# A change to a kernel

A Trainium2 kernel in Tile. Each change is traced through the code before it is run; then its result is given, and at the end why.

## The inputs

From the reference program:

~~~python
D_MODEL = 2048
BATCH = 1
SEQ = 256
DEPTH = 1
DEC_BATCH = 8
DEC_SEQ = 1
PAST_LEN = 2048
PAGE_SIZE = 128
POOL_WIDTH = D_MODEL // 4
POOL_WINDOWS = (2, 4, 8, 16)
POOL_GROUPS = len(POOL_WINDOWS)
POOL_GROUP_DIM = POOL_WIDTH // POOL_GROUPS
POOL_BUF = max(POOL_WINDOWS) - 1
LRU_WIDTH = D_MODEL // 2
LRU_BLOCKS = 8
LRU_BLOCK_DIM = LRU_WIDTH // LRU_BLOCKS
LRU_CONV = 4
LRU_C = 8.0
CONF_WIDTH = D_MODEL // 4
CONF_CONV = 31
D_FF = 4 * D_MODEL
N_BRANCH = 3
IN_COLS = POOL_WIDTH + 2 * LRU_WIDTH + 2 * CONF_WIDTH
EPS = 1e-6
kernel_name = "hybrid_pool_rglru_conformer_step"
~~~

The reference program's inputs, by name, type and shape:

~~~text
x_prompt: float32 [1, 256, 2048]
x_sample: float32 [8, 1, 2048]
state_pool: float32 [1, 8, 15, 512]
state_lru_conv: float32 [1, 8, 3, 1024]
state_lru_h: float32 [1, 8, 1024]
state_conf_conv: float32 [1, 8, 30, 512]
g_mix: float32 [1, 2048]
w_in: float32 [1, 2048, 3584]
w_pool_grp: float32 [1, 4, 128, 128]
pool_scale: float32 [1, 512]
w_pool_br: float32 [1, 512, 2048]
w_lru_conv: float32 [1, 4, 1024]
b_lru_conv: float32 [1, 1024]
w_lru_a: float32 [1, 8, 128, 128]
b_lru_a: float32 [1, 1024]
w_lru_x: float32 [1, 8, 128, 128]
b_lru_x: float32 [1, 1024]
lru_lambda: float32 [1, 1024]
w_lru_br: float32 [1, 1024, 2048]
w_conf_conv: float32 [1, 31, 512]
b_conf_conv: float32 [1, 512]
g_conf: float32 [1, 512]
b_conf: float32 [1, 512]
w_conf_br: float32 [1, 512, 2048]
w_gate: float32 [1, 2048, 6144]
b_gate: float32 [1, 6144]
w_out: float32 [1, 2048, 2048]
g_mlp: float32 [1, 2048]
w_up: float32 [1, 2048, 8192]
w_down: float32 [1, 8192, 2048]
g_final: float32 [2048]
~~~

## The kernel

This version passes the check below.

~~~python
from contextlib import ExitStack
import numpy as np
import concourse.bass as bass
import concourse.tile as tile
from concourse import mybir
from concourse._compat import with_exitstack
F32 = mybir.dt.float32
F32R = mybir.dt.float32r
AF = mybir.ActivationFunctionType
ALU = mybir.AluOpType
AX = mybir.AxisListType
P = 128
D = 2048
TP = 256
TS = 8
N = TP + TS
KD = D // P
EPS = 1e-6
GELU_C = 1.5957691216057308
GELU_K = 0.044715
_PARAMS = [("g_mix", 16), ("pool_scale", 4), ("w_lru_conv", 32), ("b_lru_conv", 8), ("b_lru_a", 8),
           ("b_lru_x", 8), ("lru_lambda", 8), ("w_conf_conv", 124), ("b_conf_conv", 4), ("g_conf", 4),
           ("b_conf", 4), ("b_gate", 48), ("g_mlp", 16), ("g_final", 16), ("count", 16)]
PCOL, _at = {}, 0
for _n, _c in _PARAMS:
    PCOL[_n] = (_at, _at + _c)
    _at += _c
NPAR = _at
S_POOL, S_LC, S_CC, S_H = 0, 512, 768, 1760
S_IN = 1824
O_POOL, O_LC, O_CC, O_H = 1824, 1884, 1908, 2028
S_OUT = 2036
CH = 1024
NRAW = 6
NHI = 3
TAPS = 14
AHEAD = 2
def weight_plan():
    plan = []
    def dense(name, k, m):
        plan.append(("dense", name, k, m))
    for m in (1, 2, 6, 5):
        dense("w_in", 16, m)
    plan.append(("lru", None, 0, 0))
    for m in (0, 3, 4):
        dense("w_in", 16, m)
    for g in (0, 1):
        for br in range(3):
            dense("w_gate", 16, br * 4 + g)
            if (g, br) == (0, 0):
                plan.append(("grp", None, 0, 0))
    for g in range(4):
        if g >= 2:
            for br in range(3):
                dense("w_gate", 16, br * 4 + g)
        dense("w_pool_br", 4, g)
        dense("w_lru_br", 8, g)
        dense("w_conf_br", 4, g)
    for m in range(4):
        dense("w_out", 16, m)
    for q in range(4):
        for m in range(4):
            dense("w_up", 16, q * 4 + m)
        for m in range(4):
            plan.append(("dense", "w_down", (q * 16, 16), m))
    return plan
@with_exitstack
def hybrid_step(ctx: ExitStack, tc: tile.TileContext, x_in, par_in, st_in, wall, y_out, st_out):
    nc = tc.nc
    cpool = ctx.enter_context(tc.tile_pool(name="cpool", bufs=1))
    psum = ctx.enter_context(tc.tile_pool(name="psum", bufs=8, space=bass.MemoryType.PSUM))
    ctx.enter_context(tc.manual_schedule())
    def f(ap):
        return ap.bitcast(F32)
    raw = cpool.tile([P, NRAW, CH], F32, name="raw")
    whi = cpool.tile([P, NHI, CH], F32R, name="whi")
    wlo = cpool.tile([P, NHI, CH], F32R, name="wlo")
    X = cpool.tile([P, KD, N], F32, name="X")
    A = cpool.tile([P, 32, N], F32R, name="A")
    B = [cpool.tile([P, 8, N], F32, name=f"tmp{i}", tag=f"B{i}") for i in range(4)]
    L = cpool.tile([P, 16, N], F32R, name="L")
    qtmp = cpool.tile([P, 16 * N], F32, name="qtmp", tag="Q")
    G = cpool.tile([P, 24, N], F32, name="G")
    par = cpool.tile([P, NPAR], F32, name="par")
    st = cpool.tile([P, S_OUT], F32, name="st")
    vext = cpool.tile([P, 4, 30 + TP], F32, name="vext")
    pext = cpool.tile([P, 4, 15 + TP], F32, name="pext")
    rstd = cpool.tile([P, N], F32, name="rstd")
    ones = cpool.tile([P, P], F32, name="ones")
    eps = cpool.tile([P, 1], F32, name="eps")
    sp = cpool.tile([P, 8], F32, name="sp")
    def pv(name, i=None, n=1):
        a, b = PCOL[name]
        return par[:, a:b] if i is None else par[:, a + i:a + i + n]
    def acc():
        return psum.tile([P, 512], F32, name="acc", tag="acc")
    Gf = G.rearrange("p a n -> p (a n)")
    done = set()
    plan = weight_plan()
    chunks = []
    for gi, (kind, name, k, m) in enumerate(plan):
        if kind == "dense":
            n = (k[1] if isinstance(k, tuple) else k) // 2
            chunks += [(gi, c, n) for c in range(n)]
        elif kind == "lru":
            chunks += [(gi, 0, 2), (gi, 1, 2)]
        else:
            chunks += [(gi, 0, 1), None]
    n_pairs = len(chunks) // 2
    def dma_pair(p):
        s = (2 * p) % NRAW
        if p >= n_pairs:
            return
        if p == 0:
            for j in range(4):
                nc.sync.dma_start(raw[:, s + j // 2, (j % 2) * 512:(j % 2 + 1) * 512],
                                  wall[p, :, j * 512:(j + 1) * 512])
                nc.sync.dma_start(X[:, 2 * j:2 * j + 2, :], x_in[:, 2 * j:2 * j + 2, :])
        elif chunks[2 * p + 1] is None:
            nc.sync.dma_start(raw[:, s, :512], wall[p, :, :512])
        else:
            nc.sync.dma_start(raw[:, s:s + 2, :], wall[p].rearrange("p (a c) -> p a c", a=2))
    def split(j):
        if j >= len(chunks) or chunks[j] is None:
            return
        r, h, lo = raw[:, j % NRAW, :], whi[:, j % NHI, :], wlo[:, j % NHI, :]
        size = 512 if j < 2 else CH
        end = 512 if plan[chunks[j][0]][0] == "grp" else CH
        for a in range(0, end, size):
            s = slice(a, min(end, a + size))
            nc.scalar.copy(h[:, s], r[:, s])
            nc.vector.tensor_tensor(lo[:, s], r[:, s], f(h[:, s]), op=ALU.subtract)
    def mm3(ps, whi_t, wlo_t, xh, xl, first, last):
        nc.tensor.matmul(ps[:, :N], whi_t, xh, start=first, stop=False)
        nc.tensor.matmul(ps[:, :N], whi_t, xl, start=False, stop=False)
        nc.tensor.matmul(ps[:, :N], wlo_t, xh, start=False, stop=last)
    queues = {"pool": [], "lru": [], "conf": [], "conf2": []}
    ready_at = dict.fromkeys(queues, 0)
    credit = {"act": 0.0, "dve": 0.0, "pool": 0.0}
    income = {"act": 1.5, "dve": 1.4, "pool": 2.6}
    now = [0]
    delayed = []
    def stage(q, eng, cost, fns, gap=1):
        queues[q].append([eng, cost, list(fns), gap])
    def need(q, flag):
        queues[q].append(flag)
    def mark(q, flag):
        stage(q, "none", 0.0, [lambda: done.add(flag)], 0)
    def later(n, fn):
        delayed.append((now[0] + n, fn))
    def run_bg():
        for item in [d for d in delayed if d[0] <= now[0]]:
            delayed.remove(item)
            item[1]()
        for e in credit:
            credit[e] = min(credit[e] + income[e], income[e])
        for q in ("pool", "conf", "conf2", "lru") if "b_term" in done else ("pool", "lru", "conf", "conf2"):
            todo = queues[q]
            while todo and ready_at[q] <= now[0]:
                if isinstance(todo[0], str):
                    if todo[0] not in done:
                        break
                    todo.pop(0)
                    continue
                eng, cost, fns, gap = todo[0]
                if eng != "none" and credit[eng] <= 0:
                    break
                fns.pop(0)()
                if eng != "none":
                    credit[eng] -= cost
                if not fns:
                    todo.pop(0)
                    ready_at[q] = now[0] + gap
    def spend(**kw):
        for e, c in kw.items():
            credit[e] -= c
    def inverse_root(dst, ps, scale, t):
        nc.scalar.activation(dst, ps, AF.Sqrt, bias=eps, scale=scale)
        nc.vector.reciprocal(dst, dst)
        nc.vector.tensor_scalar(t, ps, scale, EPS, op0=ALU.mult, op1=ALU.add)
        nc.vector.tensor_tensor(t, t, dst, op=ALU.mult)
        nc.vector.tensor_tensor(t, t, dst, op=ALU.mult)
        nc.vector.tensor_scalar(t, t, -0.5, 1.5, op0=ALU.mult, op1=ALU.add)
        nc.vector.tensor_tensor(dst, dst, t, op=ALU.mult)
    def rms_close(total):
        ps = acc()
        nc.tensor.matmul(ps[:, :N], ones, total, start=True, stop=True)
        inverse_root(rstd, ps[:, :N], 1.0, G[:, 19, :])
    def split_scaled(hi, lo, x, g):
        nc.scalar.activation(hi, x, AF.Copy, scale=g)
        nc.vector.scalar_tensor_tensor(lo, x, g, f(hi), op0=ALU.mult, op1=ALU.subtract)
    def split_plain(hi, lo, x):
        nc.scalar.copy(hi, x)
        nc.vector.tensor_tensor(lo, x, f(hi), op=ALU.subtract)
    nc.scalar.dma_start(par[:, :16], par_in[:, :16])
    dma_pair(0)
    nc.vector.memset(ones, 1.0 / D)
    nc.vector.memset(eps, EPS)
    dma_pair(1)
    nc.sync.dma_start(X[:, 8:12, :], x_in[:, 8:12, :])
    dma_pair(2)
    nc.sync.dma_start(X[:, 12:16, :], x_in[:, 12:16, :])
    nc.gpsimd.dma_start(par[:, 16:], par_in[:, 16:])
    nc.gpsimd.dma_start(st[:, :S_IN], st_in)
    el = B[0].rearrange("p a n -> p (a n)")[:, :8 * (TP + 3)].rearrange("p (a n) -> p a n", a=8)
    nc.gpsimd.memset(el[:, :, 0:3], 0.0)
    nc.gpsimd.memset(vext[:, :, 0:30], 0.0)
    nc.gpsimd.memset(pext[:, :, 0:15], 0.0)
    sq_tot = G[:, 20, :]
    def x_tile(k):
        split_scaled(A[:, k, :], A[:, 16 + k, :], X[:, k, :], pv("g_mix", k))
        t = sq_tot if k == 0 else G[:, 21 + k % 3, :]
        if k % 2:
            nc.scalar.activation(t, X[:, k, :], AF.Square)
        else:
            nc.gpsimd.tensor_tensor(t, X[:, k, :], X[:, k, :], op=ALU.mult)
        if k:
            nc.gpsimd.tensor_tensor(sq_tot, sq_tot, t, op=ALU.add)
    def softplus():
        sc = G[:, 17, :]
        t0, t1, t2, w = (sc[:, 8 * i:8 * i + 8] for i in range(4))
        lam = pv("lru_lambda")
        nc.scalar.activation(t0, lam, AF.Abs)
        nc.scalar.activation(w, t0, AF.Exp, scale=-1.0)
        nc.vector.tensor_scalar(t0, w, 2.0, None, op0=ALU.add)
        nc.vector.reciprocal(t1, t0)
        nc.vector.tensor_tensor(t0, w, t1, op=ALU.mult)
        nc.vector.tensor_tensor(t1, t0, t0, op=ALU.mult)
        terms = 10
        nc.vector.memset(t2, 2.0 / (2 * terms + 1))
        for i in range(terms - 1, -1, -1):
            nc.vector.tensor_tensor(t2, t2, t1, op=ALU.mult)
            nc.vector.tensor_scalar(t2, t2, 2.0 / (2 * i + 1), None, op0=ALU.add)
        nc.vector.tensor_tensor(t2, t2, t0, op=ALU.mult)
        nc.vector.tensor_scalar(t0, lam, -1.0, 0.0, op0=ALU.mult, op1=ALU.max)
        nc.vector.tensor_tensor(t2, t2, t0, op=ALU.add)
        nc.vector.tensor_scalar(sp, t2, 4.0, None, op0=ALU.mult)
    st_lc = st[:, S_LC:S_LC + 256].rearrange("p (c b k) -> p c b k", c=8, b=8)
    st_cc = st[:, S_CC:S_CC + 992].rearrange("p (c b k) -> p c b k", c=4, b=8)
    st_po = st[:, S_POOL:S_POOL + 512].rearrange("p (c b k) -> p c b k", c=4, b=8)
    st_h = st[:, S_H:S_H + 64].rearrange("p (c b) -> p c b", c=8)
    XC = G[:, 0:8, :]
    W = 15 + TP
    H, GEL, RA, TM = B
    def two(c):
        return slice(2 * c, 2 * c + 2)
    def lru_x_evac(ct, ps):
        nc.vector.tensor_tensor(el[:, ct, 3:], ps[:, :TP], rstd[:, :TP], op=ALU.mult)
        nc.vector.tensor_tensor(st_lc[:, ct, :, 3], ps[:, TP:N], rstd[:, TP:], op=ALU.mult)
        spend(dve=0.5)
    def lru_conv(cts):
        w0 = PCOL["w_lru_conv"][0]
        def first(ct):
            w = w0 + 4 * ct + 3
            nc.scalar.activation(XC[:, ct, :TP], el[:, ct, 3:], AF.Identity, bias=pv("b_lru_conv", ct),
                                 scale=par[:, w:w + 1])
        def tap(ct, k):
            w = w0 + 4 * ct + k
            nc.vector.scalar_tensor_tensor(XC[:, ct, :TP], el[:, ct, k:k + TP], par[:, w:w + 1], XC[:, ct, :TP],
                                           op0=ALU.mult, op1=ALU.add)
        stage("lru", "act", 0.4, [lambda ct=ct: first(ct) for ct in cts])
        stage("lru", "dve", 0.34, [lambda ct=ct, k=k: tap(ct, k) for ct in cts for k in range(3)], 0)
    def lru_conv_sample():
        tmp = Gf[:, 8 * N:8 * N + 256].rearrange("p (c b k) -> p c b k", c=8, b=8)
        xs = XC[:, :, TP:N]
        def products():
            wb = pv("w_lru_conv").rearrange("p (c k) -> p c k", c=8)[:, :, None, :].to_broadcast([P, 8, 8, 4])
            nc.gpsimd.tensor_tensor(tmp, st_lc, wb, op=ALU.mult)
            nc.gpsimd.tensor_copy(st[:, O_LC:O_LC + 24].rearrange("p (c k) -> p c k", c=8), el[:, :, TP:TP + 3])
        def sums():
            nc.vector.tensor_reduce(xs, tmp, op=ALU.add, axis=AX.X)
            nc.vector.tensor_tensor(xs, xs, pv("b_lru_conv")[:, :, None].to_broadcast([P, 8, 8]), op=ALU.add)
        stage("lru", "pool", 1.0, [products])
        stage("lru", "dve", 0.5, [sums])
    def stage_split(q, n, hi, lo, x, gap=1):
        stage(q, "act", 0.55, [lambda i=i: nc.scalar.copy(hi(i), x(i)) for i in range(n)])
        stage(q, "dve", 0.62, [lambda i=i: nc.vector.tensor_tensor(lo(i), x(i), f(hi(i)), op=ALU.subtract)
                               for i in range(n)], gap)
    def lo_two(t, at=8):
        return lambda c: t[:, at + 2 * c:at + 2 * c + 2, :]
    def hi_two(t):
        return lambda c: t[:, 2 * c:2 * c + 2, :]
    def lru_gate_mm(ct, c, j):
        hi, lo = whi[:, c % NHI, :], wlo[:, c % NHI, :]
        out = []
        for t in range(2):
            s = slice((2 * j + t) * P, (2 * j + t + 1) * P)
            ps = acc()
            mm3(ps, hi[:, s], lo[:, s], L[:, ct, :], L[:, 8 + ct, :], True, True)
            out.append(ps)
        nc.scalar.activation(RA[:, ct, :], out[0][:, :N], AF.Sigmoid, bias=pv("b_lru_a", ct))
        nc.scalar.activation(TM[:, ct, :], out[1][:, :N], AF.Sigmoid, bias=pv("b_lru_x", ct))
        nc.gpsimd.tensor_tensor(XC[:, ct, :], XC[:, ct, :], TM[:, ct, :], op=ALU.mult)
        spend(act=0.8, pool=0.7)
    def lru_tail():
        def tanh(ct):
            nc.scalar.activation(TM[:, ct, :], RA[:, ct, :], AF.Tanh, scale=sp[:, ct:ct + 1])
        def root(c):
            nc.scalar.activation(TM[:, two(c), :], TM[:, two(c), :], AF.Sqrt, scale=4.0)
        def a_of(c):
            nc.vector.tensor_scalar(RA[:, two(c), :], RA[:, two(c), :], 2.0, -1.0, op0=ALU.mult, op1=ALU.add)
        def times(c, t):
            nc.gpsimd.tensor_tensor(TM[:, two(c), :], TM[:, two(c), :], t[:, two(c), :], op=ALU.mult)
        def scan(ct):
            nc.vector.tensor_tensor_scan(H[:, ct, :TP], RA[:, ct, :TP], TM[:, ct, :TP], 0.0,
                                         op0=ALU.mult, op1=ALU.add)
        def sample():
            hs = H[:, :, TP:N]
            nc.gpsimd.tensor_tensor(hs, RA[:, :, TP:N], st_h, op=ALU.mult)
            nc.gpsimd.tensor_tensor(hs, hs, TM[:, :, TP:N], op=ALU.add)
            nc.gpsimd.tensor_copy(st_h, hs)
            nc.gpsimd.tensor_copy(st[:, O_H:O_H + 8], H[:, :, TP - 1])
        stage("lru", "act", 0.4, [lambda ct=ct: tanh(ct) for ct in range(8)])
        stage("lru", "pool", 0.1, [lambda: nc.gpsimd.memset(TM[:, :, 0:1], 1.0)])
        stage("lru", "act", 0.55, [lambda c=c: nc.scalar.activation(RA[:, two(c), :], TM[:, two(c), :], AF.Copy, bias=1.0)
                                   for c in range(4)], 0)
        stage("lru", "act", 0.55, [lambda c=c: root(c) for c in range(4)], 0)
        stage("lru", "dve", 1.7, [lambda ct=ct: nc.vector.reciprocal(RA[:, ct, :], RA[:, ct, :]) for ct in range(8)])
        stage("lru", "pool", 1.26, [lambda c=c: times(c, RA) for c in range(4)])
        stage("lru", "pool", 1.26, [lambda c=c: times(c, XC) for c in range(4)], 0)
        mark("lru", "b_term")
        stage("lru", "dve", 0.35, [lambda c=c: a_of(c) for c in range(4)])
        stage("lru", "dve", 0.6, [lambda ct=ct: scan(ct) for ct in range(8)])
        stage("lru", "pool", 1.0, [sample])
    def gel_evac(ct, ps):
        nc.vector.tensor_tensor(GEL[:, ct, :], ps[:, :N], rstd, op=ALU.mult)
        spend(dve=0.4)
    def gelu(c0):
        cs = (c0, c0 + 1)
        def times(c, dst, t):
            nc.gpsimd.tensor_tensor(dst[:, two(c), :], dst[:, two(c), :], t[:, two(c), :], op=ALU.mult)
        def act(c, src, func, **kw):
            nc.scalar.activation(RA[:, two(c), :], src[:, two(c), :], func, **kw)
        stage("lru", "act", 0.55, [lambda c=c: act(c, GEL, AF.Square) for c in cs], 0)
        stage("lru", "act", 0.55, [lambda c=c: act(c, RA, AF.Copy, bias=1.0, scale=GELU_K) for c in cs])
        stage("lru", "pool", 1.26, [lambda c=c: times(c, RA, GEL) for c in cs])
        stage("lru", "act", 0.55, [lambda c=c: act(c, RA, AF.Sigmoid, scale=GELU_C) for c in cs])
        stage("lru", "pool", 1.26, [lambda c=c: times(c, GEL, RA) for c in cs])
        stage("lru", "pool", 1.26, [lambda c=c: times(c, GEL, H) for c in cs])
        mark("lru", ("gelu", c0))
    CT = G[:, 12:16, :]
    SG = G[:, 16:20, :]
    VC = G[:, 20:24, :]
    def cb_evac(ct, ps):
        nc.vector.tensor_tensor(SG[:, ct, :], ps[:, :N], rstd, op=ALU.mult)
        spend(dve=0.4)
        def rest():
            nc.scalar.activation(SG[:, ct, :], SG[:, ct, :], AF.Sigmoid)
            nc.gpsimd.tensor_tensor(SG[:, ct, :], SG[:, ct, :], rstd, op=ALU.mult)
            spend(act=0.4, pool=0.7)
        later(1 + ct // 2, rest)
    def ca_evac(ct, ps):
        nc.vector.tensor_tensor(vext[:, ct, 30:], ps[:, :TP], SG[:, ct, :TP], op=ALU.mult)
        nc.vector.tensor_tensor(st_cc[:, ct, :, 30], ps[:, TP:N], SG[:, ct, TP:], op=ALU.mult)
        spend(dve=0.5)
    def conf():
        wc = PCOL["w_conf_conv"][0]
        g4 = range(4)
        def start(ct):
            nc.scalar.activation(VC[:, ct, :TP], vext[:, ct, 30:], AF.Identity, bias=pv("b_conf_conv", ct),
                                 scale=par[:, wc + 31 * ct + 30:wc + 31 * ct + 31])
        def tap(ct, k):
            w = wc + 31 * ct + k
            nc.vector.scalar_tensor_tensor(VC[:, ct, :TP], vext[:, ct, k:k + TP], par[:, w:w + 1], VC[:, ct, :TP],
                                           op0=ALU.mult, op1=ALU.add)
        def product(ct, k, dst):
            w = wc + 31 * ct + k
            nc.scalar.activation(dst[:, ct, :TP], vext[:, ct, k:k + TP], AF.Copy, scale=par[:, w:w + 1])
        def gather(dst, src, ct):
            nc.gpsimd.tensor_tensor(dst[:, ct, :TP], dst[:, ct, :TP], src[:, ct, :TP], op=ALU.add)
        tmp = qtmp[:, 7 * W:7 * W + 992].rearrange("p (c b k) -> p c b k", c=4, b=8)
        vs = VC[:, :, TP:N]
        def products():
            wb = pv("w_conf_conv").rearrange("p (c k) -> p c k", c=4)[:, :, None, :].to_broadcast([P, 4, 8, 31])
            nc.gpsimd.tensor_tensor(tmp, st_cc, wb, op=ALU.mult)
            nc.gpsimd.tensor_copy(st[:, O_CC:O_CC + 120].rearrange("p (c k) -> p c k", c=4), vext[:, :, TP:TP + 30])
        def sums():
            nc.vector.tensor_reduce(vs, tmp, op=ALU.add, axis=AX.X)
            nc.vector.tensor_tensor(vs, vs, pv("b_conf_conv")[:, :, None].to_broadcast([P, 4, 8]), op=ALU.add)
        def total(src):
            nc.gpsimd.tensor_tensor(CT[:, 0:2, :], src[:, 0:2, :], src[:, 2:4, :], op=ALU.add)
            nc.gpsimd.tensor_tensor(CT[:, 0, :], CT[:, 0, :], CT[:, 1, :], op=ALU.add)
        kept = []
        def ones_mm():
            kept.append(acc())
            nc.tensor.matmul(kept[-1][:, :N], ones, CT[:, 0, :], start=True, stop=True)
        def wide(i):
            return CT[:, i, None, :].to_broadcast([P, 2, N])
        def act(ct):
            nc.scalar.activation(SG[:, ct, :], VC[:, ct, :], AF.Sigmoid, bias=pv("b_conf", ct), scale=pv("g_conf", ct))
        def affine(ct):
            nc.vector.tensor_scalar(VC[:, ct, :], VC[:, ct, :], pv("g_conf", ct), pv("b_conf", ct),
                                    op0=ALU.mult, op1=ALU.add)
        def mul(ct):
            nc.gpsimd.tensor_tensor(VC[:, ct, :], VC[:, ct, :], SG[:, ct, :], op=ALU.mult)
        q = "conf"
        stage(q, "pool", 2.6, [products])
        stage(q, "act", 0.4, [lambda ct=ct: start(ct) for ct in g4])
        stage(q, "dve", 1.3, [sums])
        mark(q, "conf rows")
        stage(q, "dve", 0.34, [lambda ct=ct, k=k: tap(ct, k) for ct in g4 for k in range(TAPS)])
        for k in range(TAPS, 30):
            dst = SG if k == TAPS else CT
            stage("conf2", "act", 0.4, [lambda ct=ct, k=k, d=dst: product(ct, k, d) for ct in g4])
            if k > TAPS:
                stage("conf2", "pool", 0.7, [lambda ct=ct: gather(SG, CT, ct) for ct in g4], 0)
        mark("conf2", "conf2")
        need(q, "conf2")
        stage(q, "pool", 0.7, [lambda ct=ct: gather(VC, SG, ct) for ct in g4], 0)
        stage(q, "pool", 2.0, [lambda: total(VC)], 2)
        stage(q, "none", 0.0, [ones_mm])
        stage(q, "act", 0.4, [lambda: nc.scalar.activation(CT[:, 2, :], kept[0][:, :N], AF.Copy, scale=4.0)])
        stage(q, "dve", 0.62, [lambda c=c: nc.vector.tensor_tensor(VC[:, two(c), :], VC[:, two(c), :], wide(2),
                                                                   op=ALU.subtract) for c in range(2)])
        stage(q, "act", 0.55, [lambda c=c: nc.scalar.activation(SG[:, two(c), :], VC[:, two(c), :], AF.Square)
                               for c in range(2)])
        stage(q, "pool", 2.0, [lambda: total(SG)], 2)
        stage(q, "none", 0.0, [ones_mm])
        stage(q, "dve", 3.4, [lambda: inverse_root(CT[:, 3, :], kept[1][:, :N], 4.0, CT[:, 1, :])])
        stage(q, "dve", 0.62, [lambda c=c: nc.vector.tensor_tensor(VC[:, two(c), :], VC[:, two(c), :], wide(3),
                                                                   op=ALU.mult) for c in range(2)])
        mark(q, "normed")
        stage(q, "act", 0.45, [lambda ct=ct: act(ct) for ct in g4])
        stage(q, "dve", 0.3, [lambda ct=ct: affine(ct) for ct in g4])
        stage(q, "pool", 0.7, [lambda ct=ct: mul(ct) for ct in g4])
        mark(q, "swished")
        stage_split(q, 2, lambda c: Q(slice(4 + 2 * c, 6 + 2 * c)), lambda c: Q(slice(12 + 2 * c, 14 + 2 * c)),
                    lambda c: VC[:, 2 * c:2 * c + 2, :])
        mark(q, "conf")
    def pool_evac(gi, ps):
        nc.vector.tensor_tensor(pext[:, gi, 15:], ps[:, :TP], rstd[:, :TP], op=ALU.mult)
        nc.vector.tensor_tensor(st_po[:, gi, :, 15], ps[:, TP:N], rstd[:, TP:], op=ALU.mult)
        spend(dve=0.5)
    Sa = qtmp[:, 0:4 * W].rearrange("p (g n) -> p g n", g=4)
    Sb = qtmp[:, 4 * W:7 * W].rearrange("p (g n) -> p g n", g=3)
    DU = G[:, 8:12, :]
    q_at = []
    def Q(s):
        if not q_at:
            q_at.append(cpool.tile([P, 16, N], F32R, name="Q", tag="Q"))
        return q_at[0][:, s, :]
    def pooling():
        def part(i, g0):
            return (pext, Sa, Sb, Sa, Sb)[i][:, g0 - (i in (2, 4)):, :]
        def add(i):
            lo = 1 << i
            dst, src = part(i + 1, i), part(i, i)
            nc.gpsimd.tensor_tensor(dst[:, :, 2 * lo - 1:], src[:, :, 2 * lo - 1:], src[:, :, lo - 1:W - lo],
                                    op=ALU.add)
        def rows():
            nc.gpsimd.tensor_copy(st[:, O_POOL:O_POOL + 60].rearrange("p (c k) -> p c k", c=4),
                                  pext[:, :, TP:TP + 15])
        def diff(gi):
            w = 2 << gi
            s = part(gi + 1, gi)[:, 0, 15:]
            d = DU[:, gi, :]
            u = pext[:, gi, 15:]
            nc.vector.scalar_tensor_tensor(d[:, 16:TP], s[:, 16:], 1.0 / w, u[:, 16:], op0=ALU.mult, op1=ALU.subtract)
            nc.vector.scalar_tensor_tensor(s[:, :16], pv("count"), 1.0 / w, s[:, :16], op0=ALU.max, op1=ALU.mult)
            nc.vector.tensor_tensor(d[:, :16], s[:, :16], u[:, :16], op=ALU.subtract)
            us = st_po[:, gi, :, 15]
            nc.vector.tensor_reduce(d[:, TP:N], st_po[:, gi, :, 16 - w:], op=ALU.add, axis=AX.X)
            nc.vector.scalar_tensor_tensor(d[:, TP:N], d[:, TP:N], 1.0 / w, us, op0=ALU.mult, op1=ALU.subtract)
        stage("pool", "pool", 2.0, [lambda i=i: add(i) for i in range(4)])
        stage("pool", "pool", 0.3, [rows], 0)
        stage("pool", "dve", 0.8, [lambda gi=gi: diff(gi) for gi in range(4)])
        stage_split("pool", 2, lambda c: Q(slice(2 * c, 2 * c + 2)), lambda c: Q(slice(8 + 2 * c, 10 + 2 * c)), lambda c: DU[:, 2 * c:2 * c + 2, :])
        mark("pool", "pool")
    def grp_mm(c):
        assert {"pool", "conf rows"} <= done
        hi, lo = whi[:, c % NHI, :], wlo[:, c % NHI, :]
        for gi in range(4):
            s = slice(gi * P, (gi + 1) * P)
            ps = acc()
            mm3(ps, hi[:, s], lo[:, s], Q(gi), Q(8 + gi), True, True)
            nc.scalar.activation(DU[:, gi, :], ps[:, :N], AF.Copy, scale=pv("pool_scale", gi))
        stage_split("pool", 2, lambda c: Q(slice(2 * c, 2 * c + 2)), lambda c: Q(slice(8 + 2 * c, 10 + 2 * c)), lambda c: DU[:, 2 * c:2 * c + 2, :])
        mark("pool", "grp")
    M = []
    def bpart(k):
        return M[k // 8][:, k % 8, :], M[2 + k // 8][:, k % 8, :]
    def gate_evac(br, g, m, ps):
        assert "b_term" in done and ("grp" in done or (g, br) in ((0, 0), (0, 1)))
        assert g == 0 or {0: "normed", 1: "swished", 2: "conf"}[br] in done
        t = G[:, (g % 2) * 12 + br * 4 + m, :]
        nc.vector.tensor_tensor(t, ps[:, :N], rstd, op=ALU.mult)
        def rest():
            nc.scalar.activation(t, t, AF.Sigmoid, bias=pv("b_gate", br * 16 + g * 4 + m))
            spend(act=0.45)
        spend(dve=0.4)
        later(1 + m // 2, rest)
    def branch_evac(br, g, m, ps):
        assert {"grp", "lru", "conf"} <= done
        t = G[:, (g % 2) * 12 + br * 4 + m, :]
        k = g * 4 + m
        nc.vector.tensor_tensor(t, ps[:, :N], t, op=ALU.mult)
        spend(dve=0.4)
        if br:
            nc.gpsimd.tensor_tensor(t, t, G[:, (g % 2) * 12 + br * 4 - 4 + m, :], op=ALU.add)
            spend(pool=0.7)
        if br == 2:
            if not M:
                M.extend(cpool.tile([P, 8, N], F32R, name=f"mrg{i}", tag=f"B{i}") for i in range(4))
            hi, lo = bpart(k)
            later_split(hi, lo, t, 1)
    def later_split(hi, lo, x, n):
        def one():
            nc.scalar.copy(hi, x)
            spend(act=0.4)
        def other():
            nc.vector.tensor_tensor(lo, x, f(hi), op=ALU.subtract)
            spend(dve=0.35)
        later(n, one)
        later(n + 1, other)
    sq2 = G[:, 20, :]
    def out_evac(m, ps):
        nc.vector.tensor_tensor(X[:, m, :], X[:, m, :], ps[:, :N], op=ALU.add)
        spend(dve=0.4)
        def one():
            nc.scalar.activation(A[:, m, :], X[:, m, :], AF.Copy, scale=pv("g_mlp", m))
            square_add(m)
            spend(act=0.8)
        def other():
            nc.vector.scalar_tensor_tensor(A[:, 16 + m, :], X[:, m, :], pv("g_mlp", m), f(A[:, m, :]),
                                           op0=ALU.mult, op1=ALU.subtract)
            spend(dve=0.35)
        later(m % 4 // 2, one)
        later(m % 4 // 2 + 1, other)
        if m == KD - 1:
            later(4, lambda: rms_close(sq2))
    def square_add(m):
        t = sq2 if m == 0 else G[:, 21 + m % 3, :]
        nc.scalar.activation(t, X[:, m, :], AF.Square)
        if m:
            nc.gpsimd.tensor_tensor(sq2, sq2, t, op=ALU.add)
    def hid(q, k):
        if q % 2 == 0:
            return bpart(k)
        return L[:, k, :], Q(k)
    def up_evac(q, m, ps):
        hi, lo = hid(q, m)
        t = G[:, m % 8, :]
        nc.vector.scalar_tensor_tensor(t, ps[:, :N], 0.0, rstd, op0=ALU.max, op1=ALU.mult)
        spend(dve=0.4)
        def one():
            nc.scalar.activation(t, t, AF.Square)
            nc.scalar.copy(hi, t)
            spend(act=0.8)
        def other():
            nc.vector.tensor_tensor(lo, t, f(hi), op=ALU.subtract)
            spend(dve=0.35)
        later(1 + m % 4 // 2, one)
        later(2 + m % 4 // 2, other)
    def down_evac(q, m, ps):
        nc.vector.tensor_tensor(X[:, m, :], X[:, m, :], ps[:, :N], op=ALU.add)
        spend(dve=0.4)
        if q == 3:
            def rest():
                square_add(m)
                nc.scalar.activation(X[:, m, :], X[:, m, :], AF.Copy, scale=pv("g_final", m))
            later(0, rest)
    def group(gi):
        kind, name, k, m = plan[gi]
        if name == "w_in":
            def rhs(i):
                return A[:, i, :], A[:, 16 + i, :]
            fn = {0: pool_evac, 1: lru_x_evac, 2: lambda c, p: lru_x_evac(4 + c, p), 3: gel_evac,
                  4: lambda c, p: gel_evac(4 + c, p), 5: ca_evac, 6: cb_evac}[m]
            return rhs, fn
        if name == "w_gate":
            return (lambda i: (A[:, i, :], A[:, 16 + i, :])), (lambda c, p: gate_evac(m // 4, m % 4, c, p))
        if name == "w_pool_br":
            return (lambda i: (Q(i), Q(8 + i))), (lambda c, p: branch_evac(0, m, c, p))
        if name == "w_lru_br":
            return (lambda i: (L[:, i, :], L[:, 8 + i, :])), (lambda c, p: branch_evac(1, m, c, p))
        if name == "w_conf_br":
            return (lambda i: (Q(4 + i), Q(12 + i))), (lambda c, p: branch_evac(2, m, c, p))
        if name == "w_out":
            return bpart, (lambda c, p: out_evac(m * 4 + c, p))
        if name == "w_up":
            return (lambda i: (A[:, i, :], A[:, 16 + i, :])), (lambda c, p: up_evac(m // 4, (m % 4) * 4 + c, p))
        q = k[0] // 16
        return (lambda i: hid(q, i)), (lambda c, p: down_evac(q, m * 4 + c, p))
    def after(gi):
        kind, name, k, m = plan[gi]
        if name == "w_in":
            if m in (1, 2):
                lru_conv(range(4 * m - 4, 4 * m))
                if m == 2:
                    lru_conv_sample()
                    stage_split("lru", 4, hi_two(L), lo_two(L), lambda c: XC[:, 2 * c:2 * c + 2, :])
                    mark("lru", "xc")
            elif m == 5:
                conf()
            elif m == 0:
                pooling()
            elif m in (3, 4):
                gelu(2 * (m - 3))
                if m == 4:
                    need("lru", "pool")
                    stage_split("lru", 4, hi_two(L), lo_two(L), lambda c: GEL[:, 2 * c:2 * c + 2, :])
                    mark("lru", "lru")
    for j in range(AHEAD):
        x_tile(2 * j)
        split(j)
        x_tile(2 * j + 1)
    dma_pair(3)
    pss = None
    for i, ch in enumerate(chunks):
        now[0] = i
        split(i + AHEAD)
        if i == 0:
            softplus()
        if i < 6:
            x_tile(2 * i + 4)
            x_tile(2 * i + 5)
        if i == 6:
            rms_close(sq_tot)
        if ch is not None:
            gi, c, n = ch
            kind = plan[gi][0]
            hi, lo = whi[:, i % NHI, :], wlo[:, i % NHI, :]
            if kind == "dense":
                rhs, fn = group(gi)
                if c == 0:
                    pss = [acc() for _ in range(4)]
                for kt in range(2):
                    xh, xl = rhs(2 * c + kt)
                    for m in range(4):
                        s = slice(kt * 512 + m * P, kt * 512 + (m + 1) * P)
                        mm3(pss[m], hi[:, s], lo[:, s], xh, xl, c == 0 and kt == 0, c == n - 1 and kt == 1)
                if c == n - 1:
                    for m in range(4):
                        fn(m, pss[m])
                    after(gi)
            elif kind == "lru":
                for j in range(4):
                    lru_gate_mm(4 * c + j, i, j)
                if c == 1:
                    lru_tail()
            else:
                grp_mm(i)
        if i % 2 == 1:
            dma_pair((i + 7) // 2)
        run_bg()
    while delayed:
        now[0] += 1
        run_bg()
    assert not any(queues.values())
    nc.gpsimd.dma_start(st_out, st)
    rms_close(sq2)
    rb = rstd[:, None, :]
    for a, b, eng in ((0, 3, nc.vector), (3, 5, nc.gpsimd), (5, 8, nc.vector), (8, 10, nc.gpsimd), (10, 13, nc.vector),
                      (13, 16, nc.vector)):
        eng.tensor_tensor(X[:, a:b, :], X[:, a:b, :], rb.to_broadcast([P, b - a, N]), op=ALU.mult)
        (nc.sync if eng is nc.vector else nc.gpsimd).dma_start(y_out[:, a:b, :], X[:, a:b, :])
def _vec(a):
    return a.reshape(-1, P).T
def _taps(a):
    k, c = a.shape
    return a.reshape(k, c // P, P).transpose(2, 1, 0).reshape(P, -1)
def _rows(a, pad):
    b, r, c = a.shape
    out = np.zeros((P, c // P, b, r + pad), a.dtype)
    out[..., :r] = a.reshape(b, r, c // P, P).transpose(3, 2, 0, 1)
    return out.reshape(P, -1)
def _stream(w):
    plan = weight_plan()
    parts = []
    for kind, name, k, m in plan:
        if kind == "dense":
            k0, n = k if isinstance(k, tuple) else (0, k)
            a = w[name][k0 * P:(k0 + n) * P, m * 512:(m + 1) * 512]
            parts.append(a.reshape(n // 4, 4, P, 512).transpose(0, 2, 1, 3).reshape(n // 4, P, 2048))
        elif kind == "lru":
            a = np.stack([w["w_lru_a"], w["w_lru_x"]], 1)
            parts.append(a.reshape(16, P, P).transpose(1, 0, 2).reshape(1, P, 2048))
        else:
            a = np.zeros((1, P, 2048), w["w_pool_grp"].dtype)
            a[0, :, :512] = w["w_pool_grp"].transpose(1, 0, 2).reshape(P, 512)
            parts.append(a)
    return np.concatenate(parts, 0)
def kernel(**inputs):
    import concourse.bacc as _bacc
    from concourse.bass_utils import run_bass_kernel_spmd as _run
    a = {n: np.asarray(v) for n, v in inputs.items()}
    tok = np.concatenate([a["x_prompt"][0], a["x_sample"][:, 0]], 0)
    x = np.ascontiguousarray(tok.reshape(N, KD, P).transpose(2, 1, 0))
    count = np.array([1.0 / (t + 1) for t in range(16)], np.float32)
    par = []
    for n, _ in _PARAMS:
        if n == "count":
            par.append(np.broadcast_to(count, (P, 16)))
        elif n in ("w_lru_conv", "w_conf_conv"):
            par.append(_taps(a[n][0]))
        else:
            par.append(_vec(a[n].reshape(-1)))
    par = np.ascontiguousarray(np.concatenate(par, 1))
    st = np.ascontiguousarray(np.concatenate([
        _rows(a["state_pool"][0], 1), _rows(a["state_lru_conv"][0], 1), _rows(a["state_conf_conv"][0], 1),
        _rows(a["state_lru_h"][0][:, None, :], 0)], 1))
    wall = _stream({n: a[n][0] for n in ("w_in", "w_pool_grp", "w_pool_br", "w_lru_a", "w_lru_x", "w_lru_br",
                                         "w_conf_br", "w_gate", "w_out", "w_up", "w_down")})
    nc = _bacc.Bacc("TRN2", target_bir_lowering=False, num_devices=1)
    arrays = {"x_dram": x, "par_dram": par, "st_dram": st, "wall_dram": wall}
    args = [nc.dram_tensor(n, v.shape, mybir.dt.from_np(v.dtype), kind="ExternalInput").ap()
            for n, v in arrays.items()]
    args.append(nc.dram_tensor("y_dram", (P, KD, N), F32, kind="ExternalOutput").ap())
    args.append(nc.dram_tensor("so_dram", (P, S_OUT), F32, kind="ExternalOutput").ap())
    with tile.TileContext(nc) as tc:
        hybrid_step(tc, *args)
    r = _run(nc, [arrays], core_ids=[0])
    y, so = r.results[0]["y_dram"], r.results[0]["so_dram"]
    y = y.reshape(P, KD, N).transpose(2, 1, 0).reshape(N, D)
    yp = np.ascontiguousarray(y[:TP])[None]
    ys = np.ascontiguousarray(y[TP:])[:, None]
    def rows_s(at, c, k):
        v = so[:, at:at + c * TS * k].reshape(P, c, TS, k)[..., 1:]
        return np.ascontiguousarray(v.transpose(2, 3, 1, 0).reshape(1, TS, k - 1, c * P))
    def rows_p(at, c, k):
        v = so[:, at:at + c * k].reshape(P, c, k)
        return np.ascontiguousarray(v.transpose(2, 1, 0).reshape(1, 1, k, c * P))
    h_s = np.ascontiguousarray(so[:, S_H:S_H + 64].reshape(P, 8, TS).transpose(2, 1, 0).reshape(1, TS, 1024))
    h_p = np.ascontiguousarray(so[:, O_H:O_H + 8].T.reshape(1, 1, 1024))
    return (yp, ys, rows_p(O_POOL, 4, 15), rows_p(O_LC, 8, 3), h_p, rows_p(O_CC, 4, 30),
            rows_s(S_POOL, 4, 16), rows_s(S_LC, 8, 4), h_s, rows_s(S_CC, 4, 31))
~~~

## The check

Each version is built for the chip and then run in the instruction-level simulator with its race detector on. The run must end, and the outputs must be finite and agree with the reference within bounds. A version can fail by a data race, a semaphore race, a deadlock, NaN or inf, wrong values, a read of memory that it has not written, or a refusal by the build. The simulator fills memory that was never written with NaN and refuses most reads of bytes that still belong to an earlier tile. Tile gives a tile its slot at its first write; tiles of one tag take their slots in the order in which the code first writes them, while other ready work may be reordered; a deadlock over slots is found when the kernel is built.

## Change 1, to the kernel above

~~~diff
--- before.py
+++ after.py
@@ -33,6 +33,7 @@
 CH = 1024
 NRAW = 6
 NHI = 3
+WARM = 8
 TAPS = 14
 AHEAD = 2
 def weight_plan():
@@ -68,7 +69,7 @@
 def hybrid_step(ctx: ExitStack, tc: tile.TileContext, x_in, par_in, st_in, wall, y_out, st_out):
     nc = tc.nc
     cpool = ctx.enter_context(tc.tile_pool(name="cpool", bufs=1))
-    psum = ctx.enter_context(tc.tile_pool(name="psum", bufs=8, space=bass.MemoryType.PSUM))
+    psum = ctx.enter_context(tc.tile_pool(name="psum", bufs=7, space=bass.MemoryType.PSUM))
     ctx.enter_context(tc.manual_schedule())
     def f(ap):
         return ap.bitcast(F32)
@@ -89,11 +90,14 @@
     ones = cpool.tile([P, P], F32, name="ones")
     eps = cpool.tile([P, 1], F32, name="eps")
     sp = cpool.tile([P, 8], F32, name="sp")
+    gfin = cpool.tile([P, KD], F32, name="gfin")
     def pv(name, i=None, n=1):
         a, b = PCOL[name]
         return par[:, a:b] if i is None else par[:, a + i:a + i + n]
     def acc():
         return psum.tile([P, 512], F32, name="acc", tag="acc")
+    def stat():
+        return psum.tile([P, 512], F32, name="stat", tag="stat", bufs=1)
     Gf = G.rearrange("p a n -> p (a n)")
     done = set()
     plan = weight_plan()
@@ -111,25 +115,23 @@
         s = (2 * p) % NRAW
         if p >= n_pairs:
             return
-        if p == 0:
-            for j in range(4):
-                nc.sync.dma_start(raw[:, s + j // 2, (j % 2) * 512:(j % 2 + 1) * 512],
-                                  wall[p, :, j * 512:(j + 1) * 512])
-                nc.sync.dma_start(X[:, 2 * j:2 * j + 2, :], x_in[:, 2 * j:2 * j + 2, :])
-        elif chunks[2 * p + 1] is None:
+        if chunks[2 * p + 1] is None:
             nc.sync.dma_start(raw[:, s, :512], wall[p, :, :512])
         else:
             nc.sync.dma_start(raw[:, s:s + 2, :], wall[p].rearrange("p (a c) -> p a c", a=2))
-    def split(j):
+    def dma_part(c, a, b):
+        nc.sync.dma_start(raw[:, c % NRAW, a:b], wall[c // 2, :, c % 2 * CH + a:c % 2 * CH + b])
+    def dma_x(a, b):
+        nc.sync.dma_start(X[:, a:b, :], x_in[:, a:b, :])
+    def split(j, half=None):
         if j >= len(chunks) or chunks[j] is None:
             return
         r, h, lo = raw[:, j % NRAW, :], whi[:, j % NHI, :], wlo[:, j % NHI, :]
-        size = 512 if j < 2 else CH
-        end = 512 if plan[chunks[j][0]][0] == "grp" else CH
-        for a in range(0, end, size):
-            s = slice(a, min(end, a + size))
-            nc.scalar.copy(h[:, s], r[:, s])
-            nc.vector.tensor_tensor(lo[:, s], r[:, s], f(h[:, s]), op=ALU.subtract)
+        s = slice(0, 512 if plan[chunks[j][0]][0] == "grp" else CH)
+        if half is not None:
+            s = slice(half * 512, half * 512 + 512)
+        nc.scalar.copy(h[:, s], r[:, s])
+        nc.vector.tensor_tensor(lo[:, s], r[:, s], f(h[:, s]), op=ALU.subtract)
     def mm3(ps, whi_t, wlo_t, xh, xl, first, last):
         nc.tensor.matmul(ps[:, :N], whi_t, xh, start=first, stop=False)
         nc.tensor.matmul(ps[:, :N], whi_t, xl, start=False, stop=False)
@@ -174,18 +176,20 @@
     def spend(**kw):
         for e, c in kw.items():
             credit[e] -= c
+    def root_seed(dst, ps, scale):
+        nc.scalar.activation(dst, ps, AF.Ln, bias=eps, scale=scale)
+        nc.scalar.activation(dst, dst, AF.Exp, scale=-0.5)
     def inverse_root(dst, ps, scale, t):
-        nc.scalar.activation(dst, ps, AF.Sqrt, bias=eps, scale=scale)
-        nc.vector.reciprocal(dst, dst)
-        nc.vector.tensor_scalar(t, ps, scale, EPS, op0=ALU.mult, op1=ALU.add)
-        nc.vector.tensor_tensor(t, t, dst, op=ALU.mult)
-        nc.vector.tensor_tensor(t, t, dst, op=ALU.mult)
-        nc.vector.tensor_scalar(t, t, -0.5, 1.5, op0=ALU.mult, op1=ALU.add)
+        root_seed(dst, ps, scale)
+        nc.vector.tensor_tensor(t, dst, dst, op=ALU.mult)
+        nc.vector.scalar_tensor_tensor(t, ps, EPS / scale, t, op0=ALU.add, op1=ALU.mult)
+        nc.vector.tensor_scalar(t, t, -0.5 * scale, 1.5, op0=ALU.mult, op1=ALU.add)
         nc.vector.tensor_tensor(dst, dst, t, op=ALU.mult)
     def rms_close(total):
-        ps = acc()
+        ps = stat()
         nc.tensor.matmul(ps[:, :N], ones, total, start=True, stop=True)
         inverse_root(rstd, ps[:, :N], 1.0, G[:, 19, :])
+        spend(dve=1.4, act=0.8)
     def split_scaled(hi, lo, x, g):
         nc.scalar.activation(hi, x, AF.Copy, scale=g)
         nc.vector.scalar_tensor_tensor(lo, x, g, f(hi), op0=ALU.mult, op1=ALU.subtract)
@@ -193,15 +197,21 @@
         nc.scalar.copy(hi, x)
         nc.vector.tensor_tensor(lo, x, f(hi), op=ALU.subtract)
     nc.scalar.dma_start(par[:, :16], par_in[:, :16])
-    dma_pair(0)
+    dma_part(0, 0, 512)
+    dma_x(0, 1)
+    dma_part(0, 512, CH)
+    dma_x(1, 2)
     nc.vector.memset(ones, 1.0 / D)
     nc.vector.memset(eps, EPS)
-    dma_pair(1)
-    nc.sync.dma_start(X[:, 8:12, :], x_in[:, 8:12, :])
-    dma_pair(2)
-    nc.sync.dma_start(X[:, 12:16, :], x_in[:, 12:16, :])
-    nc.gpsimd.dma_start(par[:, 16:], par_in[:, 16:])
-    nc.gpsimd.dma_start(st[:, :S_IN], st_in)
+    nc.scalar.copy(sp[:, 0:1], eps)
+    warm = stat()
+    for _ in range(WARM):
+        nc.tensor.matmul(warm[:, :P], ones, ones, start=True, stop=True)
+    for c in range(1, 6):
+        dma_part(c, 0, CH)
+        dma_x(2 * c, 2 * c + 2)
+    dma_x(12, 14)
+    dma_x(14, 16)
     el = B[0].rearrange("p a n -> p (a n)")[:, :8 * (TP + 3)].rearrange("p (a n) -> p a n", a=8)
     nc.gpsimd.memset(el[:, :, 0:3], 0.0)
     nc.gpsimd.memset(vext[:, :, 0:30], 0.0)
@@ -210,7 +220,7 @@
     def x_tile(k):
         split_scaled(A[:, k, :], A[:, 16 + k, :], X[:, k, :], pv("g_mix", k))
         t = sq_tot if k == 0 else G[:, 21 + k % 3, :]
-        if k % 2:
+        if k >= 4:
             nc.scalar.activation(t, X[:, k, :], AF.Square)
         else:
             nc.gpsimd.tensor_tensor(t, X[:, k, :], X[:, k, :], op=ALU.mult)
@@ -382,7 +392,7 @@
             nc.gpsimd.tensor_tensor(CT[:, 0, :], CT[:, 0, :], CT[:, 1, :], op=ALU.add)
         kept = []
         def ones_mm():
-            kept.append(acc())
+            kept.append(stat())
             nc.tensor.matmul(kept[-1][:, :N], ones, CT[:, 0, :], start=True, stop=True)
         def wide(i):
             return CT[:, i, None, :].to_broadcast([P, 2, N])
@@ -528,10 +538,10 @@
         later(m % 4 // 2 + 1, other)
         if m == KD - 1:
             later(4, lambda: rms_close(sq2))
-    def square_add(m):
+    def square_add(m, add=True):
         t = sq2 if m == 0 else G[:, 21 + m % 3, :]
         nc.scalar.activation(t, X[:, m, :], AF.Square)
-        if m:
+        if m and add:
             nc.gpsimd.tensor_tensor(sq2, sq2, t, op=ALU.add)
     def hid(q, k):
         if q % 2 == 0:
@@ -556,8 +566,8 @@
         spend(dve=0.4)
         if q == 3:
             def rest():
-                square_add(m)
-                nc.scalar.activation(X[:, m, :], X[:, m, :], AF.Copy, scale=pv("g_final", m))
+                square_add(m, m < KD - 2)
+                nc.scalar.activation(X[:, m, :], X[:, m, :], AF.Copy, scale=gfin[:, m:m + 1])
             later(0, rest)
     def group(gi):
         kind, name, k, m = plan[gi]
@@ -600,39 +610,57 @@
                     need("lru", "pool")
                     stage_split("lru", 4, hi_two(L), lo_two(L), lambda c: GEL[:, 2 * c:2 * c + 2, :])
                     mark("lru", "lru")
-    for j in range(AHEAD):
-        x_tile(2 * j)
-        split(j)
-        x_tile(2 * j + 1)
+    def tile_mm(i, c, kt, m, rhs, pss, stop):
+        s = slice(kt * 512 + m * P, kt * 512 + (m + 1) * P)
+        xh, xl = rhs(2 * c + kt)
+        mm3(pss[m], whi[:, i % NHI, s], wlo[:, i % NHI, s], xh, xl, c == 0 and kt == 0, stop)
+    x_tile(0)
+    split(0, 0)
+    x_tile(1)
+    split(0, 1)
+    x_tile(2)
+    split(1)
+    x_tile(3)
     dma_pair(3)
+    nc.sync.dma_start(par[:, 16:], par_in[:, 16:])
+    nc.sync.dma_start(st[:, :S_IN], st_in)
     pss = None
     for i, ch in enumerate(chunks):
         now[0] = i
         split(i + AHEAD)
-        if i == 0:
+        if i == 8:
+            rms_close(sq_tot)
+        if i == 12:
             softplus()
+            nc.vector.tensor_scalar(gfin, pv("g_final"), -0.5, None, op0=ALU.mult)
         if i < 6:
             x_tile(2 * i + 4)
             x_tile(2 * i + 5)
-        if i == 6:
-            rms_close(sq_tot)
         if ch is not None:
             gi, c, n = ch
             kind = plan[gi][0]
-            hi, lo = whi[:, i % NHI, :], wlo[:, i % NHI, :]
             if kind == "dense":
                 rhs, fn = group(gi)
                 if c == 0:
                     pss = [acc() for _ in range(4)]
-                for kt in range(2):
-                    xh, xl = rhs(2 * c + kt)
+                last = i == len(chunks) - 1
+                if i < len(chunks) - 2:
+                    for kt in range(2):
+                        for m in range(4):
+                            tile_mm(i, c, kt, m, rhs, pss, c == n - 1 and kt == 1)
+                elif last:
                     for m in range(4):
-                        s = slice(kt * 512 + m * P, kt * 512 + (m + 1) * P)
-                        mm3(pss[m], hi[:, s], lo[:, s], xh, xl, c == 0 and kt == 0, c == n - 1 and kt == 1)
+                        for b in range(4):
+                            tile_mm(i - 1 + b // 2, c - 1 + b // 2, b % 2, m, rhs, pss, b == 3)
                 if c == n - 1:
-                    for m in range(4):
-                        fn(m, pss[m])
-                    after(gi)
+                    if gi == 0:
+                        first_evac = [lambda m=m, ps=pss[m], fn=fn: fn(m, ps) for m in range(4)]
+                        later(1, lambda: [e() for e in first_evac])
+                        later(1, lambda: after(0))
+                    else:
+                        for m in range(4):
+                            fn(m, pss[m])
+                        after(gi)
             elif kind == "lru":
                 for j in range(4):
                     lru_gate_mm(4 * c + j, i, j)
@@ -640,6 +668,8 @@
                     lru_tail()
             else:
                 grp_mm(i)
+        if i == 140:
+            nc.gpsimd.dma_start(st_out, st)
         if i % 2 == 1:
             dma_pair((i + 7) // 2)
         run_bg()
@@ -647,13 +677,20 @@
         now[0] += 1
         run_bg()
     assert not any(queues.values())
-    nc.gpsimd.dma_start(st_out, st)
-    rms_close(sq2)
-    rb = rstd[:, None, :]
-    for a, b, eng in ((0, 3, nc.vector), (3, 5, nc.gpsimd), (5, 8, nc.vector), (8, 10, nc.gpsimd), (10, 13, nc.vector),
-                      (13, 16, nc.vector)):
-        eng.tensor_tensor(X[:, a:b, :], X[:, a:b, :], rb.to_broadcast([P, b - a, N]), op=ALU.mult)
-        (nc.sync if eng is nc.vector else nc.gpsimd).dma_start(y_out[:, a:b, :], X[:, a:b, :])
+    ps = stat()
+    for k, t in enumerate((20, 21 + (KD - 2) % 3, 21 + (KD - 1) % 3)):
+        nc.tensor.matmul(ps[:, :N], ones, G[:, t, :], start=k == 0, stop=k == 2)
+    root_seed(rstd, ps[:, :N], 1.0)
+    t = G[:, 19, :]
+    nc.vector.tensor_tensor(t, rstd, rstd, op=ALU.mult)
+    nc.vector.scalar_tensor_tensor(t, ps[:, :N], EPS, t, op0=ALU.add, op1=ALU.mult)
+    nc.vector.scalar_tensor_tensor(rstd, t, -3.0, rstd, op0=ALU.add, op1=ALU.mult)
+    at = 0
+    for n in (1, 1, 2, 4, 4, 4):
+        s = slice(at, at + n)
+        nc.vector.tensor_tensor(X[:, s, :], X[:, s, :], rstd[:, None, :].to_broadcast([P, n, N]), op=ALU.mult)
+        nc.sync.dma_start(y_out[:, s, :], X[:, s, :])
+        at += n
 def _vec(a):
     return a.reshape(-1, P).T
 def _taps(a):
~~~

### Trace

1. The hunks in order:
   - `WARM = 8` is added.
   - The PSUM pool goes from 8 to 7 bufs, with a new tag `stat` at bufs=1.
   - A new SBUF tile `gfin` [P,16] is added.
   - The first loads are re-cut into `dma_part`/`dma_x`, and `split` takes a half.
   - `inverse_root` uses Ln and Exp as its seed; `rms_close` and `ones_mm` use `stat()`.
   - Warm matmuls are added, and the `par`/`st` loads move to the sync queue.
   - Squares for k>=4 move to ScalarE.
   - The last two squares are left out of `sq2`, and `gfin` replaces `g_final`.
   - `rms_close(sq_tot)` moves from i=6 to i=8, and `softplus` to i=12.
   - Group 0's evacuation is deferred by one trip, and the last two chunks are merged.
   - `st_out` goes at i=140, and the tail is rewritten.

2. PSUM space. [P,512] F32 is 2 KiB, one bank. Seven `acc` and one `stat` give 8 banks, exactly what there is.

3. SBUF is near the limit, so it is added in bytes per partition.
   - raw 24576, whi+wlo 24576, X 16896, A 33792, B 33792, L 16896, Q 16896, G 25344: 192768.
   - par 316×4=1264, st 8144, vext 4576, pext 4336, rstd 1056, ones 512: 212656.
   - Padding to 32 bytes adds 16 each for par, st and pext; eps 32, sp 32, gfin 64: 212832.
   - The Trainium skill's SBUF page leaves 224−16, about 208 KiB. It fits, with next to nothing spare.

4. First loads. Chunk 0 comes in two halves, and chunks 1..5 fill raw slots 1..5. X gets 0, 1, then 2..11 from `dma_x(2 * c, 2 * c + 2)`, then 12..13 and 14..15, so all 16 are written. `dma_pair(3)` reuses slots 0,1 after `split(0,0)`, `split(0,1)` and `split(1)` in the code; Tile orders that write after those reads. At i=1 `dma_pair(4)` takes slots 2,3 after `split(2)` and `split(3)`. `x_tile` reads only par[:, :16], which is loaded on the scalar queue. All bytes have a writer.

5. Warm matmuls. `ones` is set by VectorE first. The output uses `start=True` and is never read. The copy of `eps` into `sp[:, 0:1]` is overwritten later by `softplus`. The next `stat` tile waits only for PE writes already issued.

6. Is group 0's late evacuation a slot deadlock? Group 0 holds acc tiles 0..3. `later(1, ...)` is registered at i=7 and fires in `run_bg` of i=8. Chunk 8 first writes tiles 4,5,6 into the three free banks, then tile 7, which needs tile 0's bank before the evacuation appears in the code. PE stops at the m=3 matmul.
   The evacuation is on VectorE, behind `split(10)` and `inverse_root`. `split(10)` rewrites whi/wlo slot 1, whose last readers are chunk 7's matmuls, earlier on PE. `inverse_root` needs the `stat` matmul, which `if i == 8: rms_close(sq_tot)` puts on PE before chunk 8. `sq_tot` needs x_tiles emitted by i=5. `st_lc` needs the st load, which waits only for early splits on sync. Nothing before the evacuation waits on the stalled matmul, so the engines have no cycle. Whether `manual_schedule` lets another engine's later work pass a waiting tile is not printed; the check's wording says other ready work may move. A residual doubt stays.

7. The deferral against the bookkeeping. `after(0)` stages `lru_conv` at i=8. The evacuations spend dve 2.0 and `rms_close` 1.4, so taps run about i=9..13, ahead of the second half staged at i=15. The second half, sample and L split end near i=26; the lru chunks are 32 and 33. L is written before its reads, and the later flags keep their timing.

8. `stat` with one bank. Its users in order are warm, i=8, kept[0], kept[1], the out `rms_close` and the tail. kept[0] is read by the activation staged before the second `ones_mm`, and kept[1] by `inverse_root` right after. Each tile's readers precede the next tile's first write in the code, and `q` is an ordered queue.

9. Numerics and operands of the root. Seed r = exp(−0.5·ln(scale·ps+EPS)). Then t = (ps+EPS/scale)·r², and −0.5·scale·t+1.5 is the same Newton step as before. `scalar_tensor_tensor` takes one PSUM tensor and one SBUF tensor, within the PSUM page's limit of one PSUM input for VectorE. G[:,19] is free at i=8; `softplus` uses G[:,17] at i=12, before `cb_evac` at i=23.

10. Tail sign. `(t−3)·r` equals −2 times the wanted r(1.5−0.5t), and `gfin` is −0.5·g_final, so the product is right. `gfin` is written at i=12, long before its read in q=3.

11. Squares. m=13 goes to G[22], 14 to G[23], 15 to G[21]. Adds run for m<14. The tail sums tiles 20, 21+14%3=23 and 21+15%3=21, with start on the first and stop on the last. m=15 overwrites G[21] only after the add of m=12, a tracked dependency. `up_evac` uses G[0..7] only.

12. Last chunks. The final group has n=8. c=6 is skipped and done at c=7 through `i - 1 + b // 2` and `c - 1 + b // 2`. Splits past the end return, so both whi/wlo slots stay intact. `stop` is at b==3. No k-tile is lost.

13. `st_out` at i=140. Counting chunks: w_in and lru fill 0..57, gates and grp 58..107, branch g=0 108..115. The assert in `branch_evac` demands "grp", "lru" and "conf" by i=109, and `sample`, `products` and `rows` come before those marks. All writes to st precede i=140. Output slices 1,1,2,4,4,4 sum to 16.

14. Weighing. No race, unwritten read or wrong value was found. The riskiest new access is acc tile 7 at chunk 8, which needs a bank freed by a later-coded evacuation; `if i == 8: rms_close(sq_tot)`, placed before the chunk's matmuls, keeps it from being circular. The remaining risk is a build-time slot deadlock, and less so the tight SBUF margin. The forecast is a pass.

Verdict before the run: it passes the check (chance of passing: 71 in 100).

### Result

The version passed the check.

## Why change 1 passed

A near version deadlocked:

~~~text
DeadlockException: Deadlock detected!
Tile acc_434 (needed by I-435, InstMatmult from kernel.py::188) is waiting for a slot of tag 'acc' (without tag= or offset=, a tile's tag is its name) of pool 'psum' (bufs=8); all of that tag's slots are held by acc_150, acc_151, acc_152, acc_153, acc_406, acc_407, acc_408, acc_409.
If the tiles on a line above must be live at the same time, raise bufs= for their tag or give some of them another tag.
  line 745, in kernel: with tile.TileContext(nc) as tc:
~~~

From that version to this one (the hunks that bear on the fault; 4 others are left out):

~~~diff
--- before.py
+++ after.py
@@ -70,5 +70,5 @@
     nc = tc.nc
     cpool = ctx.enter_context(tc.tile_pool(name="cpool", bufs=1))
-    psum = ctx.enter_context(tc.tile_pool(name="psum", bufs=8, space=bass.MemoryType.PSUM))
+    psum = ctx.enter_context(tc.tile_pool(name="psum", bufs=7, space=bass.MemoryType.PSUM))
     ctx.enter_context(tc.manual_schedule())
     def f(ap):
@@ -97,4 +97,6 @@
     def acc():
         return psum.tile([P, 512], F32, name="acc", tag="acc")
+    def stat():
+        return psum.tile([P, 512], F32, name="stat", tag="stat", bufs=1)
     Gf = G.rearrange("p a n -> p (a n)")
     done = set()
@@ -185,5 +187,5 @@
         nc.vector.tensor_tensor(dst, dst, t, op=ALU.mult)
     def rms_close(total):
-        ps = acc()
+        ps = stat()
         nc.tensor.matmul(ps[:, :N], ones, total, start=True, stop=True)
         inverse_root(rstd, ps[:, :N], 1.0, G[:, 19, :])
@@ -627,4 +629,6 @@
         now[0] = i
         split(i + AHEAD)
+        if i == 8:
+            rms_close(sq_tot)
         if i == 12:
             softplus()
@@ -652,12 +656,10 @@
                     if gi == 0:
                         first_evac = [lambda m=m, ps=pss[m], fn=fn: fn(m, ps) for m in range(4)]
-                        later(2, lambda: [e() for e in first_evac])
-                        later(2, lambda: after(0))
+                        later(1, lambda: [e() for e in first_evac])
+                        later(1, lambda: after(0))
                     else:
                         for m in range(4):
                             fn(m, pss[m])
                         after(gi)
-                if i == 8:
-                    rms_close(sq_tot)
             elif kind == "lru":
                 for j in range(4):
~~~

The tightest place is chunk 8. Group 0's four `acc` tiles are still unread, because `later(1, ...)` places their evacuation in `run_bg` at i=8, after chunk 8's matmuls. With `bufs=7`, group 1's fourth tile must wait for a bank, and `lru_x_evac` frees one only after reading `rstd`. `if i == 8: rms_close(sq_tot)` stands before those matmuls and takes its bank from `stat`, so `rstd` needs neither the waiting matmul nor an `acc` bank. The wait has an end.

The near version called `rms_close` after chunk 8's matmuls, drew from `acc`, and deferred the evacuation by `later(2, ...)`. The message's holders, acc_150 to acc_153 and acc_406 to acc_409, are by the code the four tiles of group 0 and the four of group 1: all eight slots. acc_434 is the tile of `rms_close`: the named line 188, counted from the hunk header, is its matmul on `ones`, and the number follows acc_409 by the 24 matmuls of chunk 8. That tile needed group 0's release, the release needed `rstd`, and `rstd` needed that tile.

The deciding rule, that a tile waits until a slot of its tag is released, comes from the message; the cycle comes from the code. Moving `rms_close` with `bufs=8` and no `stat` is not run.

On a chip. No chip run of this version is shown, and a pass in the simulator leaves that open.

The trace in hindsight. Step 6 decided it: it found the eighth `acc` tile waiting on a later-coded evacuation and closed the circle with the early `rms_close`. Step 8 closed the one-bank `stat` reuse. The sums of step 3 recount to 212832 bytes, and the chunk ranges of step 13 hold.

Step 6 left open whether `manual_schedule` lets another engine pass a waiting tile; the build and run settle that for this order. Step 7's "end near i=26" is an estimate, not counted on the page; the pass supports only that L was ready in time.

To carry over. When evacuation of PSUM tiles is deferred past the next group's matmuls, count the live tiles of the tag, and check that whatever the evacuation reads is produced earlier in the code and without a bank of that same tag.
